# A change to a kernel

A Trainium2 kernel in raw Bass. Each change is traced through the code before it is run; then its result is given, and at the end why.

## The inputs

From the reference program:

~~~python
D_MODEL = 1024
BATCH = 1
SEQ = 2048
DEPTH = 1
D_MIX = D_MODEL
HG_HEADS = 4
HG_DK = 128
HG_DV = 128
HG_WIDTH = HG_HEADS * HG_DV
HG_CHUNK = 64
AT_HEADS = 8
AT_HEAD_DIM = 64
AT_WIDTH = AT_HEADS * AT_HEAD_DIM
DILATED_PATTERNS = ((128, 1), (512, 4), (2048, 16))
ATT_BLOCK = 128
ROPE_THETA = 10000.0
NORM_EPS = 1e-6
IN_SPLITS = (HG_HEADS * HG_DK, HG_HEADS * HG_DK, HG_WIDTH, HG_WIDTH,
             AT_WIDTH, AT_WIDTH, AT_WIDTH, AT_WIDTH)
IN_COLS = sum(IN_SPLITS)
kernel_name = "hgrn2_dilated_attn_parallel_hybrid"
_drawn_inputs = setup_inputs
def setup_inputs(seed: int = 0) -> dict:
    key = jax.random.key(seed)
    ks = jax.random.split(key, 8)
    x = jax.random.normal(ks[0], (BATCH, SEQ, D_MODEL), jnp.float32)
    norm_w = 1.0 + 0.02 * jax.random.normal(ks[1], (DEPTH, D_MODEL), jnp.float32)
    w_in = jax.random.normal(ks[2], (DEPTH, D_MODEL, IN_COLS), jnp.float32) * D_MODEL ** -0.5
    hgrn_lb_logits = 0.5 * jax.random.normal(ks[3], (DEPTH + 1, HG_HEADS * HG_DK), jnp.float32)
    hg_norm_w = 1.0 + 0.02 * jax.random.normal(ks[4], (DEPTH, HG_HEADS * HG_DV), jnp.float32)
    w_out = jax.random.normal(ks[5], (DEPTH, D_MIX, D_MODEL), jnp.float32) * D_MIX ** -0.5
    final_norm_w = 1.0 + 0.02 * jax.random.normal(ks[6], (D_MODEL,), jnp.float32)
    return {"x": x, "norm_w": norm_w, "w_in": w_in, "hgrn_lb_logits": hgrn_lb_logits,
            "hg_norm_w": hg_norm_w, "w_out": w_out, "final_norm_w": final_norm_w}
def setup_inputs(seed=0):
    import zlib
    import numpy as np
    out = dict(_drawn_inputs(seed))
    spreads = {}
    factors = {'norm_w': 4.613, 'hgrn_lb_logits': 2.71, 'hg_norm_w': 7.514, 'final_norm_w': 2.738}
    for name, (base, spread) in spreads.items():
        noise = np.random.default_rng([zlib.crc32(name.encode()), seed]).standard_normal(out[name].shape)
        drawn = base * np.exp(spread * noise) if base else spread * noise
        out[name] = __import__('jax').numpy.asarray(drawn.astype(out[name].dtype))
    for name, factor in factors.items():
        out[name] = (out[name] * factor).astype(out[name].dtype)
    return out
~~~

## The kernel

This version passes the check below. Parts that the changes do not touch are left out, as marked.

~~~python
import itertools
from contextlib import ExitStack
import numpy as np
import concourse.bass as bass
from concourse import mybir
F32 = mybir.dt.float32
F32R = mybir.dt.float32r
I32 = mybir.dt.int32
ALU = mybir.AluOpType
ACT = mybir.ActivationFunctionType
P = 128
SEQ, D = 2048, 1024
KT_N = D // P
TILES = SEQ // P
HG_UNITS, AT_UNITS = 4, 4
DENSE = HG_UNITS
AT_BLOCKS = AT_UNITS * 4
AT_TILES = AT_UNITS * 16
HG_PIECES = 4 * (2 * HG_UNITS + 3)
GC = 256
# ... lines 21 to 23 left out
NEAR_SLOTS = 3
FAR_SLOTS = 6
AT_SLOTS = 3
MX_SLOTS = 4
BLOCKS = 4
BT = SEQ // BLOCKS
# ... lines 30 to 47 left out
    return sum(k == kind for k, _ in HG_STEPS[:HG_STEPS.index(("T", tile))])
# ... lines 49 to 55 left out
def filler_bank(kind, n):
    if n == 0 and kind != "Z":
        return 0 if kind == "A" else 7
    index = 3 * n + {"A": -1, "B": 0, "Z": 4}[kind]
    return 7 if index % 2 else 0
# ... lines 61 to 65 left out
    runs, kk, many = [], 0, tile // CH % BLOCKS + 1
    while kk < many:
        run = min(many - kk, FAR_SLOTS - far_slot(tile, kk) % FAR_SLOTS)
# ... lines 69 to 73 left out
def build(nc, x, w_groups, w_units, w_out, norm_w, gate_g, lb_logits, final_w, rope, near_mask, far_mask, tri_masks, out):
# ... lines 75 to 80 left out
    with ExitStack() as ctx:
        BASE = 1152
        def at(name, start, shape, dt=F32):
            return nc.alloc_sbuf_tensor_at(name, [P] + list(shape), dt, offset=BASE + 4 * start)
        def sem(name):
            return ctx.enter_context(nc.semaphore(name))
        bank = [ctx.enter_context(nc.psum_tensor(f"bank{i}", [P, 512], F32)) for i in range(8)]
        U_HI, U_LO, W_AT, STAGE, IDENT, SG, VG, ROOM_AT, NW = 0, 16384, 32768, 40960, 41984, 42112, 42368, 42880, 57040
        ROOM = NW - ROOM_AT
        u_hi = at("u_hi", U_HI, [KT_N, SEQ], F32R)
        u_lo = at("u_lo", U_LO, [KT_N, SEQ], F32R)
# ... lines 92 to 94 left out
        ident = at("ident", IDENT, [P])
# ... lines 96 to 131 left out
        p.at = r.at - 2 * CH * GC - 2 * CH
        xt = [p.take(D) for _ in range(2)]
        p2 = Room()
        p2.at = (3 * P + 2 * HG_UNITS + 2 + 3 * HG_UNITS + 16 + (HG_UNITS + 1) * P + P)
# ... lines 136 to 147 left out
        def take(name, shape, dt=F32):
            where = spot[0]
# ... lines 150 to 155 left out
        r1, _ = take("r1", [BT])
        t2, t2_at = take("t2", [BT])
        t3, _ = take("t3", [BT])
        turned = [at("turned0", t1_at, [2, BT], F32R), at("turned1", t2_at, [2, BT], F32R)]
        tab, tab_at = take("tab", [2, BT])
        wide = at("wide", tab_at, [2, BT])
        far_v, _ = take("far_v", [FAR_SLOTS, P])
        near_v, _ = take("near_v", [NEAR_SLOTS, P])
        p_far, _ = take("p_far", [2, BT])
        far_m, _ = take("far_m", [BT])
        gate, _ = take("gate", [BT])
        st_near = [take(f"st_near{s}", [CH, 4])[0] for s in range(2)]
        st_far = [take(f"st_far{s}", [CH, 4])[0] for s in range(2)]
# ... lines 169 to 191 stand in the diff
        rstd_done, xn_done, xT_done = sem("rstd_done"), sem("xn_done"), sem("xT_done")
        un_done, uhi_done, ulo_done = sem("un_done"), sem("uhi_done"), sem("ulo_done")
        w_landed0, w_landed1, hi_done = sem("w_landed0"), sem("w_landed1"), sem("hi_done")
# ... lines 195 to 206 left out
        a_ready, b_ready, z_ready = sem("a_ready"), sem("b_ready"), sem("z_ready")
        a_read, b_read, th_done = sem("a_read"), sem("b_read"), sem("th_done")
        z_done, roped, qk_hi = sem("z_done"), sem("roped"), sem("qk_hi")
        qk_lo, ks_landed, tab_landed = sem("qk_lo"), sem("ks_landed"), sem("tab_landed")
        qd_landed = [sem(f"qd_landed{h}") for h in range(2)]
        mask_landed, s_ready, s_taken = sem("mask_landed"), sem("s_ready"), sem("s_taken")
        e_done, pt_mm, pt_near_far1 = sem("e_done"), sem("pt_mm"), sem("pt_near_far1")
        pt_far0, pv_mm, o_read = sem("pt_far0"), sem("pv_mm"), sem("o_read")
# ... lines 215 to 218 left out
        wt_read, comb_added, comb_done = sem("wt_read"), sem("comb_added"), sem("comb_done")
        comb_stored, wt_stored, wide_landed = sem("comb_stored"), sem("wt_stored"), sem("wide_landed")
        weighed, sin_done, k_first, k_second = sem("weighed"), sem("sin_done"), sem("k_first"), sem("k_second")
        wo_landed = [sem(f"wo_landed{s}") for s in range(8)]
        wo_hi_done, wo_lo_pool, wo_lo_dve = sem("wo_hi_done"), sem("wo_lo_pool"), sem("wo_lo_dve")
        fw_landed, mT_mm, mhi_done = sem("fw_landed"), sem("mT_mm"), sem("mhi_done")
        mlo_done, y_ready, hsum_done = sem("mlo_done"), sem("y_ready"), sem("hsum_done")
        hsq_done, frs_done, fin_done = sem("hsq_done"), sem("frs_done"), sem("fin_done")
        fin_stored = [sem("fin_stored0"), sem("fin_stored1")]
        xr_landed = [sem(f"xr_landed{i}") for i in range(MX_SLOTS)]
        mx_landed = [sem(f"mx_landed{i}") for i in range(MX_SLOTS)]
        at_landed = [sem(f"at_landed{i}") for i in range(AT_SLOTS)]
# ... lines 231 to 236 left out
        AHEAD = 12
        def fillers(tile, first, many):
            at_ = AHEAD + 6 * tile + first
            return fill[at_:at_ + many]
        def dst_of(piece):
# ... lines 242 to 245 left out
            if piece < HG_PIECES + 2:
                kind, half = 2, piece - HG_PIECES
            else:
                kind, half = divmod((piece - HG_PIECES - 2) % 6, 2)
# ... lines 250 to 253 left out
            cols = slice(P * kind, P * kind + P)
            return w_hi[1][:, rows, cols], w_lo[1][:, rows, cols], st_
        def gather_keys(queue, n, heads=(0, 1)):
            cols = slice((n % BLOCKS) * BT, (n % BLOCKS + 1) * BT)
            for h in heads:
                for z in range(2):
                    queue.dma_start(ks[h][64 * z:64 * z + 64, cols].bitcast(F32),
                                    turned[z][64 + 32 * h:96 + 32 * h, :, :].bitcast(F32)).then_inc(ks_landed, 16)
        def vz_bank(t, beside):
            return {"prologue": (bank[7], bank[0]), "hgrn": (bank[7], bank[4]), "dense": (bank[1], bank[2])}[beside][t % 2]
        def unit_pieces(v):
            first = HG_PIECES + 2 + 6 * (v - 1)
# ... lines 266 to 269 left out
        def _(sp):
            def after(semaphore, value):
                sp.wait_ge(semaphore, value)
                if not isinstance(value, int):
                    sp.sem_inc(passed_sp, 1)
# ... lines 275 to 345 left out
            def load_mixed(t):
                sp.dma_start(mx[t % MX_SLOTS][:, :], mixed_dram[t * P:(t + 1) * P, :]).then_inc(mx_landed[t % MX_SLOTS], 16)
            def load_residual(t):
                sp.dma_start(xr[t % MX_SLOTS][:, :], x[t * P:(t + 1) * P, :]).then_inc(xr_landed[t % MX_SLOTS], 16)
            def load_attended(t):
                sp.dma_start(at_in[t % AT_SLOTS][:, :, :],
                             at_dram.rearrange("(k p) s -> p k s", k=4)[:, :, t * P:(t + 1) * P]).then_inc(at_landed[t % AT_SLOTS], 16)
# ... lines 353 to 406 left out
            def store_weights(n):
                after(wt_read, n + 1)
                sp.dma_start(wt_dram[n].rearrange("f h (c t) -> (f h c) t", c=CH), wide[0:16, 0, 0:P]).then_inc(wt_stored, 16)
            def widen_weights(n):
                after(wt_stored, 16 * (n + 1))
                for h in range(2):
# ... lines 413 to 418 stand in the diff
                n, i = divmod(T, CH)
                v, g = divmod(n, BLOCKS)
# ... lines 421 to 425 left out
                if i == 2 and n + 1 < AT_BLOCKS:
# ... lines 427 to 432 left out
                if i == 3 and n + 1 < AT_BLOCKS:
                    after(s_ready, 3 * T + 2)
                    gather_queries(n + 1, 1)
                    if g == 3:
                        after(s_ready, 3 * T + 3)
                        gather_keys(sp, n + 1, (1,))
                if i == 3 and n + 2 < AT_BLOCKS:
                    after(b_read, n + 2)
                    if n >= 1:
                        after(comb_stored, 16 * n)
                    load_table(n + 2)
                if v + 1 < AT_UNITS and (g, i) in ((1, 2), (2, 0), (2, 3)):
# ... lines 445 to 454 stand in the diff
                if T >= 1:
                    after(pv_mm, T)
                    load_far(T)
                    if T == 2 * TILES - 2:
                        for z in range(2):
                            after(vg_stored[z], (DENSE + 2) * 128)
                    if T + 1 < AT_TILES:
                        load_near(T + 1)
                if i == 3:
                    after(e_done, 4 * T + 4)
# ... lines 465 to 478 stand in the diff
                after(mlo_done, t + 1 - AT_SLOTS)
                load_attended(t)
# ... lines 481 to 495 stand in the diff
                after(fin_done, t + 1)
                sp.dma_start(out[t * P:(t + 1) * P, :], hh[t % 2][:, :]).then_inc(fin_stored[t % 2], 16)
            after(fin_stored[0], TILES // 2 * 16)
            after(fin_stored[1], TILES // 2 * 16)
        @block.tensor
        def _(pe):
            def split_matmuls(dst, lhs_hi, lhs_lo, rhs_hi, rhs_lo, tiles=range(KT_N)):
                for k in tiles:
                    nc.tensor.matmul(dst, lhs_hi(k), rhs_hi(k), start=(k == 0), stop=False)
                    nc.tensor.matmul(dst, lhs_hi(k), rhs_lo(k), start=False, stop=False)
                    last = nc.tensor.matmul(dst, lhs_lo(k), rhs_hi(k), start=False, stop=(k == KT_N - 1))
                return last
            def phase1_tile(U, t, beside):
                if t == 0:
                    pe.wait_ge(lo_done, U * 8 + 4)
                if t >= 2:
                    pe.wait_ge(sig_done, U * 16 + (t - 1))
                if beside == "hgrn" and t % 2:
                    pe.wait_ge(kt_read, U * 4 + (blocks_before("M", t) - BLOCKS + ONE))
# ... lines 515 to 595 left out
            def filler_matmuls(kind, n, part):
                v, b = divmod(n, BLOCKS)
                bk = bank[filler_bank(kind, n)]
                if part == 0:
                    if kind == "A":
                        pe.wait_ge(lo_done, HG_PIECES - 4 if v == 0 else unit_pieces(v)[2])
                        if n >= 1:
                            pe.wait_ge(a_read, 1)
                        if n >= 2:
                            pe.wait_ge(b_read, n)
                    elif kind == "B":
                        pe.wait_ge(lo_done, HG_PIECES - 4 if v == 0 else unit_pieces(v)[4])
                        if n >= 1:
                            pe.wait_ge(b_read, 1)
                        if n >= 2:
                            pe.wait_ge(z_done, n - 1)
                    else:
                        pe.wait_ge(lo_done, HG_PIECES + 2 if v == 0 else unit_pieces(v)[5] + 1)
                        pe.wait_ge(a_read, min(n + 2, AT_BLOCKS))
                        if n + 1 == AT_BLOCKS:
                            pe.wait_ge(b_read, AT_BLOCKS)
                sl = slice(b * BT, (b + 1) * BT)
                if kind == "Z":
                    wh, wl = z_hi[:, :, :], z_lo[:, :, :]
                else:
                    cols = slice(0, P) if kind == "A" else slice(P, GC)
                    wh, wl = w_hi[1][:, :, cols], w_lo[1][:, :, cols]
                k = part
                yield nc.tensor.matmul(bk[:, :], wh[:, k, :], u_hi[:, k, sl], start=(k == 0), stop=False)
                yield nc.tensor.matmul(bk[:, :], wh[:, k, :], u_lo[:, k, sl], start=False, stop=False)
                last = nc.tensor.matmul(bk[:, :], wl[:, k, :], u_hi[:, k, sl], start=False, stop=(k == KT_N - 1))
                if k == KT_N - 1:
                    last.then_inc({"A": a_ready, "B": b_ready, "Z": z_ready}[kind], 1)
                yield last
# ... lines 630 to 635 stand in the diff
            for kind in "AB":
                for part in range(PARTS):
                    filler(kind, 0, part)
            for t in range(TILES):
                phase1_tile(DENSE + 1, t, "dense")
            for kind, n, part in fill[0:AHEAD]:
                filler(kind, n, part)
# ... lines 643 to 650 left out
            def scores(T, beside):
                n, j = divmod(T, CH)
                v, g = divmod(n, BLOCKS)
                lo = P if T % TILES == 0 else 0
                if j == 0:
                    pe.wait_ge(ks_landed, 64 * (n + 1))
                if T == 0:
                    pe.wait_ge(sig_done, (DENSE + 2) * 16)
                q = [qd[(2 * n + h) % Q_SLOTS] for h in range(2)]
                if T >= 1:
                    pe.wait_ge(s_taken, 4 * T - 2)
                for h in range(2):
                    if j == 0:
                        pe.wait_ge(qd_landed[h], 32 * (n + 1))
                    dst = bank[1][:, h * 2 * P + lo:(h + 1) * 2 * P]
                    for z in range(2):
                        last = nc.tensor.matmul(dst, q[h][:, z, j * P:(j + 1) * P], key_tiles(h, T), start=(z == 0), stop=(z == 1))
                last.then_inc(s_ready, 1)
                for h in range(2):
                    if T >= 1:
                        pe.wait_ge(s_taken, 4 * T - 1 + h)
                    keys = ks[h][:, :].rearrange("p (b c m) -> p c b m", b=BLOCKS, c=CH)[:, j, 0:g + 1, :]
                    for z in range(2):
                        last = nc.tensor.matmul(bank[2 + h][:, 0:P * (g + 1)], q[h][:, z, j::CH], keys, start=(z == 0), stop=(z == 1))
                        if z == 1:
                            last.then_inc(s_ready, 1)
                        next(beside, None)
                for _ in beside:
                    pass
# ... lines 680 to 726 left out
            def turn_weights(n):
                pe.wait_ge(wts_ready, n + 1)
                pe.wait_ge(pt_far0, 4 * (n + 1))
# ... lines 730 to 779 stand in the diff
                act.wait_ge(w_landed[i % 2], n * 32 + 16 * (i // 2 + 1))
                nc.scalar.copy(w_hi[slot][:, 2 * i:2 * i + 2, :], stage[i % 2][:, :, :]).then_inc(hi_done, 1)
            def split_unit_hi(piece):
                hi, _, raw = dst_of(piece)
                act.wait_ge(w_landed[piece % 2], 16 * (piece // 2 + 1))
                nc.scalar.copy(hi, raw).then_inc(hi_done, 1)
            def phase1_tile(U, t, beside):
                vz = vz_bank(t, beside)
                act.wait_ge(vz_ready, U * 16 + (t + 1))
                if not (isinstance(U, int) and U == 0 and t < 2):
                    act.wait_ge(vg_stored[t % 2], U * 128 + 16 * (t // 2))
                if isinstance(U, int) and U >= HG_UNITS:
                    nc.scalar.copy(vg_tile[t % 2][:, :], vz[:, 0:GC]).then_inc(sig_done, 1)
# ... lines 793 to 795 left out
                if t in SPLIT_AT.get(beside, ()):
                    if beside == "hgrn":
                        act.wait_ge(f_ready, U * 4)
                    split_hi(2 * U + 1, SPLIT_AT[beside].index(t), 1)
            for step in range(TILES + 4):
                if step < TILES:
# ... lines 802 to 804 left out
                    nc.scalar.activation(xsq, xt[step % X_SLOTS], ACT.Square,
                                         accum_out=ss[:, step:step + 1]).then_inc(xsq_done, 1)
# ... lines 807 to 869 left out
            def exps(T, far):
# ... lines 871 to 873 left out
                for h in range(2):
# ... lines 875 to 877 left out
                    nc.scalar.activation(buf, buf, ACT.Exp, scale=-1.0, bias=stt[:, j, h:h + 1],
                                         accum_out=stt[:, j, 2 + h:3 + h]).then_inc(e_done, 1)
            def take_near(T):
                act.wait_ge(pt_mm, 3 * T + 1)
                act.wait_ge(pv_mm, T)
                if T % TILES == 0:
                    nc.scalar.copy(pT[0][:, 1, :], bank[4][:, P:2 * P])
                    nc.scalar.copy(pT[0][:, 3, :], bank[4][:, 3 * P:4 * P]).then_inc(pt_near_far1, 1)
                else:
                    nc.scalar.copy(pT[0][:, :, :].rearrange("p a b -> p (a b)"), bank[4][:, :]).then_inc(pt_near_far1, 1)
            def take_far1(T):
# ... lines 889 to 891 left out
                nc.scalar.copy(pT[2][:, 0:g + 1, :].rearrange("p a b -> p (a b)"), bank[4][:, 0:P * (g + 1)]).then_inc(pt_near_far1, 1)
            def take_output(T):
# ... lines 894 to 899 left out
                half = 2 * P * (T % 2)
                nc.scalar.copy(o_nf[:, :, j * P:(j + 1) * P], bank[6][:, half:half + 2 * P].rearrange("p (f t) -> p f t", f=2)).then_inc(o_read, 1)
# ... lines 902 to 904 left out
                nc.scalar.activation(eb[:, :, :], eb[:, :, :], ACT.Exp).then_inc(exp_comb, 1)
            def out_weights_hi(j):
# ... lines 907 to 917 stand in the diff
                    take_far1(T - 1)
                if T < AT_TILES:
                    exps(T, 1)
                if i == 0 and 1 <= n < AT_BLOCKS:
# ... lines 922 to 940 stand in the diff
                    z = ((1, 3), (2, 0), (3, 2)).index((g, i))
                    if z < 2:
                        act.wait_ge((a_ready, b_ready)[z], 4 * v + 4)
                    else:
# ... lines 945 to 967 stand in the diff
                pool.wait_ge(hi_done, n * 4 + (i + 1))
                nc.gpsimd.tensor_tensor(w_lo[slot][:, 2 * i:2 * i + 2, :], stage[i % 2][:, :, :],
                                        w_hi[slot][:, 2 * i:2 * i + 2, :].bitcast(F32), ALU.subtract)\
                    .then_inc(lo_done, 1)
            def split_unit_lo(piece):
                hi, lo, raw = dst_of(piece)
                pool.wait_ge(hi_done, piece + 1)
                nc.gpsimd.tensor_tensor(lo, raw, hi.bitcast(F32), ALU.subtract).then_inc(lo_done, 1)
            def phase1_tile(U, t, beside):
                z = vg_tile[t % 2][:, P:GC]
                if not (isinstance(U, int) and U >= HG_UNITS):
                    pool.wait_ge(sig_done, U * 16 + (t + 1))
                    nc.gpsimd.tensor_tensor(z, z, sg_tile[t % 2][:, :], ALU.mult).then_inc(gate_done, 1)
                    pool.wait_ge(gate_done, U * 16 + (t + 1))
                    nc.gpsimd.tensor_tensor(z, z, g_cur, ALU.mult).then_inc(gated, 1)
                if t in SPLIT_AT[beside]:
                    split_lo(2 * U + 1, SPLIT_AT[beside].index(t), 1)
            nc.gpsimd.memset(ident[:, :], 0.0).then_inc(pool_step, 1)
# ... lines 986 to 1009 left out
            def hg_unit(u):
                for kind, b in HG_STEPS:
# ... lines 1012 to 1022 left out
                    elif kind == "K":
# ... lines 1024 to 1026 left out
                        nc.gpsimd.tensor_scalar(kb, kb, omlb[:, 0:1], None, ALU.mult).then_inc(fk_ready, 1)
                    elif kind == "O":
# ... lines 1029 to 1034 left out
                        nc.gpsimd.tensor_scalar(rs_o, ms_o, 1.0 / P, EPS, ALU.mult, ALU.add).then_inc(rs_half, 1)
# ... lines 1036 to 1042 left out
            for i in range(4):
                split_lo(2 * DENSE + 2, i, 0)
            def classes(ap):
# ... lines 1046 to 1051 stand in the diff
                nc.gpsimd.tensor_tensor(r1[64:128, :].rearrange("p (c m) -> p c m", c=CH), classes(t1[64:128, :]), classes(t3[64:128, :]),
                                        ALU.subtract).then_inc(k_first, 1)
            def keys_second(n):
                pool.wait_ge(b_read, n + 1)
                pool.wait_ge(k_first, n + 1)
                nc.gpsimd.tensor_tensor(t3[64:128, :].rearrange("p (c m) -> p c m", c=CH), classes(t1[64:128, :]), classes(t2[64:128, :]),
                                        ALU.add).then_inc(k_second, 1)
                pool.wait_ge(k_second, n + 1)
            def combine(n):
                pool.wait_ge(wide_landed, 32 * (n + 1))
                pool.wait_ge(o_read, 4 * (n + 1))
                nc.gpsimd.tensor_tensor(wide[:, 0, :], wide[:, 0, :], o_nf[:, 0, :], ALU.mult).then_inc(weighed, 1)
                far = wide[:, 1, :].rearrange("p (m c) -> p m c", c=CH)
                nc.gpsimd.tensor_tensor(far, far, o_nf[:, 1, :].rearrange("p (c m) -> p m c", c=CH), ALU.mult).then_inc(weighed, 1)
                pool.wait_ge(weighed, 2 * n + 2)
# ... lines 1067 to 1073 stand in the diff
            split_unit_lo(HG_PIECES + 1)
            split = HG_PIECES + 2
            def out_weights_lo(j):
                pool.wait_ge(wo_hi_done, j + 1)
                rows = slice(2 * (j % 4), 2 * (j % 4) + 2)
                nc.gpsimd.tensor_tensor(wo_lo[j // 4][:, rows, :], wo_raw[j // 4][:, rows, :], wo_hi[j // 4][:, rows, :].bitcast(F32),
                                        ALU.subtract).then_inc(wo_lo_pool, 1)
            for T in range(AT_TILES + 1):
# ... lines 1082 to 1090 left out
                if i == 0 and n + 1 < AT_BLOCKS:
                    keys_first(n + 1, split)
                if i == 1 and n + 1 < AT_BLOCKS and not (v + 1 < AT_UNITS and g == 2):
# ... lines 1094 to 1101 stand in the diff
                pool.wait_ge(hsq_done, t + 1)
                nc.gpsimd.tensor_scalar(ms_f[:, t:t + 1], ms_f[:, t:t + 1], 1.0 / D, EPS, ALU.mult, ALU.add).then_inc(pool_step, 1)
# ... lines 1104 to 1110 stand in the diff
            count = [0]
            def tick(ins):
                count[0] += 1
# ... lines 1114 to 1121 left out
            def tt(dst, a_, b_, op=ALU.mult):
                return nc.vector.tensor_tensor(dst, a_, b_, op)
# ... lines 1124 to 1299 left out
            def rope_a(n):
# ... lines 1301 to 1306 left out
                bk = bank[filler_bank("A", n)][:, :]
# ... lines 1308 to 1311 left out
            def rope_first(n):
                dve.wait_ge(b_ready, n + 1)
                dve.wait_ge(a_read, n + 1)
                bk = bank[filler_bank("B", n)][:, :]
# ... lines 1316 to 1318 left out
            def rope_second(n):
                bk = bank[filler_bank("B", n)][:, :]
# ... lines 1321 to 1329 left out
            def lows(T, far):
# ... lines 1331 to 1333 left out
                for h in range(2):
# ... lines 1335 to 1342 left out
                    nc.vector.tensor_tensor_reduce(out=dst, in0=src, in1=msk, scale=1.0, scalar=3e38, op0=ALU.add, op1=ALU.min,
                                                   accum_out=stt[:, j, h:h + 1]).then_inc(s_taken, 1)
# ... lines 1345 to 1349 left out
            def differences(n):
# ... lines 1351 to 1358 left out
                tt(eb[:, :, :], top[:, :, :], far[:, :, 0:2], ALU.subtract).then_inc(diff_done, 1)
# ... lines 1360 to 1373 left out
            def take_weights(n):
                dve.wait_ge(wt_mm, n + 1)
                if n >= 1:
                    dve.wait_ge(comb_stored, 16 * n)
                nc.vector.tensor_copy(wide[0:16, 0, 0:P], bank[5][0:16, 0:P]).then_inc(wt_read, 1)
            def out_weights_lo(j):
                dve.wait_ge(wo_hi_done, j + 1)
# ... lines 1381 to 1386 stand in the diff
            queries_keys_lo(0)
            dve.wait_ge(mask_landed, 32)
            dve.wait_ge(vz_ready, (DENSE + 2) * 16)
            for T in range(AT_TILES):
# ... lines 1391 to 1394 left out
                if i == 0 and n + 1 < AT_BLOCKS:
                    rope_a(n + 1)
                if i == 1 and n + 1 < AT_BLOCKS:
                    rope_second(n + 1)
                if i == 1 and n >= 1:
# ... lines 1400 to 1408 stand in the diff
                lows(T, 0)
                if T >= 1:
                    take_far0(T - 1)
                lows(T, 1)
                if i == 0 and n >= 1:
                    differences(n - 1)
                if i == 0 and n + 1 < AT_BLOCKS:
# ... lines 1416 to 1456 stand in the diff
    ang = (np.arange(SEQ, dtype=np.float32)[:, None] * inv[None, :]).astype(np.float32)
    rope = np.stack([np.cos(ang), np.sin(ang)], 0).astype(np.float32).reshape(2, BLOCKS, BT, half).transpose(1, 3, 0, 2)
    rope = np.concatenate([rope * np.float32(s) for s in (-(HD ** -0.5), -(HD ** -0.5), 1.0, 1.0)], 1)
    qi = np.arange(P)[:, None]
    dist = qi + P - np.arange(2 * P)[None, :]
    near = np.where((dist >= 0) & (dist <= 128), 0.0, -MASKED).astype(np.float32)
# ... lines 1463 to 1473 left out
def kernel(x, norm_w, w_in, hgrn_lb_logits, hg_norm_w, w_out, final_norm_w):
# ... lines 1475 to 1480 left out
    for U in range(HG_UNITS):
# ... lines 1482 to 1484 left out
    for v in range(AT_UNITS):
# ... lines 1486 to 1488 left out
        if v == 0:
            first = np.concatenate(kinds[:2], 1)
# ... lines 1491 to 1513 left out
~~~

## The check

Each version is built for the chip and then run in the instruction-level simulator with its race detector on. The run must end, and the outputs must be finite and agree with the reference within bounds. A version can fail by a data race, a semaphore race, a deadlock, NaN or inf, wrong values, a read of memory that it has not written, or a refusal by the build. The simulator fills memory that was never written with NaN and refuses most reads of bytes that still belong to an earlier tile. The race detector takes semaphore waits and drains, with what follows from them, as order. Queue order serves between TensorE's matmuls and transposes, except in the row-tile case below; on another engine it does not order a compute instruction's write after an earlier compute instruction's read, whatever the distance. It also counts as data races, when nothing orders them, two engines on one PSUM bank and 32-partition quadrant, reads included; two matmuls from different row tiles of one tiling mode into one bank and quadrant; and two Pool instructions in which different Q7 cores both read or both write the same 16 partitions, the cores being counted from each operand's start partition. A wait on an engine's compute instruction covers its earlier compute instructions. Most reads of SBUF or PSUM bytes last written under another tensor's name are refused, padding included.

## Change 1, to the kernel above

~~~diff
--- before.py
+++ after.py
@@ -169,23 +169,30 @@
         st_farn = [take(f"st_farn{s}", [CH, 4])[0] for s in range(2)]
         top, ea, eb, den, tsum = (take(s, [CH, 2])[0] for s in ("top", "ea", "eb", "den", "tsum"))
         w16, _ = take("w16", [2, 2, CH])
-        wo_hi = [at(f"wo_hi{s}", U_HI + 4096 * s, [KT_N, 512], F32R) for s in range(2)]
-        wo_lo = [at(f"wo_lo{s}", U_HI + 8192 + 4096 * s, [KT_N, 512], F32R) for s in range(2)]
-        wo_raw = [at(f"wo_raw{s}", U_HI + 8192 + 4096 * s, [KT_N, 512]) for s in range(2)]
-        spot2 = [U_LO]
+        u_raw = at("u_raw", U_LO, [KT_N, SEQ])
+        wo_hi = [u_hi[:, :, 512 * s:512 * s + 512] for s in range(2)]
+        wo_lo = [u_lo[:, :, 512 * s:512 * s + 512] for s in range(2)]
+        wo_raw = [u_raw[:, :, 512 * s:512 * s + 512] for s in range(2)]
+        strips = iter([U + SEQ * k + D + 512 * z for U in (U_HI, U_LO) for k in range(KT_N) for z in range(2)])
         def late(name, shape, dt=F32):
-            where = spot2[0]
-            spot2[0] += int(np.prod(shape))
-            assert spot2[0] <= W_AT, spot2[0]
-            return at(name, where, shape, dt)
+            where = [next(strips) for _ in range(int(np.prod(shape)) // 512)]
+            assert where[-1] - where[0] < D
+            return at(name, where[0], shape, dt)
         mT_hi = [late(f"mT_hi{s}", [KT_N, P], F32R) for s in range(2)]
         mT_lo = [late(f"mT_lo{s}", [KT_N, P], F32R) for s in range(2)]
-        at_in = [late(f"at_in{s}", [4, P]) for s in range(AT_SLOTS)]
-        mx = [late(f"mx{s}", [D // 2]) for s in range(MX_SLOTS)]
         xr = [late(f"xr{s}", [D]) for s in range(MX_SLOTS)]
         hh = [late(f"hh{s}", [D]) for s in range(2)]
         hsq, fw = late("hsq", [D]), late("fw", [D])
-        ms_f, rs_f, o_half = late("ms_f", [TILES]), late("rs_f", [TILES]), late("o_half", [1])
+        at_in = [late(f"at_in{s}", [4, P]) for s in range(AT_SLOTS)]
+        mx = [late(f"mx{s}", [D // 2]) for s in range(MX_SLOTS)]
+        last_gate = late("last_gate", [BT])
+        ms_f, rs_f, o_half = at("ms_f", STAGE, [TILES]), at("rs_f", STAGE + TILES, [TILES]), at("o_half", STAGE + 2 * TILES, [1])
+        def gate_of(n):
+            return last_gate[:, :] if n == AT_BLOCKS - 1 else gate[:, :]
+        def y_bank(t, half):
+            return ((bank[0], bank[7]) if t == 0 or t % 2 else (bank[3], bank[6]))[half]
+        def turn_bank(t):
+            return (bank[0], bank[7])[t] if t < 2 else bank[1 + t % 2]
         const_ready, tri_landed, lb_landed = sem("const_ready"), sem("tri_landed"), sem("lb_landed")
         lb_step, lb_ready, g_landed = sem("lb_step"), sem("lb_ready"), sem("g_landed")
         x_landed0, x_landed1, xsq_done = sem("x_landed0"), sem("x_landed1"), sem("xsq_done")
@@ -413,6 +420,7 @@
                     sp.dma_start(wide[HD * h:HD * h + HD, :, :], wt_dram[n, :, h, :][None, :, :].to_broadcast([HD, 2, BT]))\
                         .then_inc(wide_landed, 16)
             def load_out_weights(j):
+                after(z_ready, AT_BLOCKS - 3 + j // 4)
                 rows = slice(2 * (j % 4), 2 * (j % 4) + 2)
                 sp.dma_start(wo_raw[j // 4][:, rows, :], w_out[j // 4, :, rows, :]).then_inc(wo_landed[j], 16)
             for T in range(AT_TILES):
@@ -445,10 +453,19 @@
                     z = ((1, 2), (2, 0), (2, 3)).index((g, i))
                     load_unit_piece(unit_pieces(v + 1)[2 * z])
                     load_unit_piece(unit_pieces(v + 1)[2 * z + 1])
-                if n == AT_BLOCKS - 1 and i < 2:
+                if AT_TILES - 13 <= T < AT_TILES - 5:
+                    load_out_weights(T - (AT_TILES - 13))
+                if T == AT_TILES - 4:
                     after(z_ready, AT_BLOCKS)
-                    for j in range(4 * i, 4 * i + 4):
-                        load_out_weights(j)
+                    after(comb_stored, 16 * (AT_BLOCKS - 3))
+                    for t in range(2):
+                        load_mixed(t)
+                        load_attended(t)
+                    load_residual(0)
+                if T == AT_TILES - 3:
+                    load_residual(1)
+                    load_mixed(2)
+                    load_attended(2)
                 if i == 2 and n >= 1:
                     after(comb_done, n)
                     store_output(n - 1)
@@ -465,14 +482,11 @@
                     sp.dma_start(stat_dram[n].rearrange("(i w) -> i w", i=P),
                                  st_far[n % 2][:, :, :].rearrange("p a b -> p (a b)")).then_inc(stat_stored, 16)
                 if T == AT_TILES - 2:
-                    after(z_ready, AT_BLOCKS)
                     sp.dma_start(fw[:, :], final_w).then_inc(fw_landed, 16)
-                    for t in range(MX_SLOTS):
-                        load_mixed(t)
-                        load_residual(t)
-            after(comb_stored, 16 * (AT_BLOCKS - 3))
-            for t in range(AT_SLOTS):
-                load_attended(t)
+                    load_mixed(3)
+                    load_residual(2)
+                if T == AT_TILES - 1:
+                    load_residual(3)
             load_far_stats(AT_BLOCKS - 1)
             for t in range(AT_SLOTS, TILES):
                 after(comb_stored, 16 * (AT_BLOCKS - 3 + t // CH))
@@ -481,15 +495,15 @@
                 if t >= MX_SLOTS:
                     after(mT_mm, t + 1 - MX_SLOTS)
                     load_mixed(t)
-                    after(hsum_done, t + 1 - MX_SLOTS)
+                    after(hsum_done, 2 * (t + 1 - MX_SLOTS))
                     load_residual(t)
                     z = t - MX_SLOTS
                     after(fin_done, z + 1)
                     sp.dma_start(out[z * P:(z + 1) * P, :], hh[z % 2][:, :]).then_inc(fin_stored[z % 2], 16)
-                if t == AT_SLOTS + 2:
+                if t == AT_SLOTS + 3:
                     store_weights(AT_BLOCKS - 1)
                     widen_weights(AT_BLOCKS - 1)
-                if t == AT_SLOTS + 4:
+                if t == AT_SLOTS + 5:
                     after(comb_done, AT_BLOCKS)
                     store_output(AT_BLOCKS - 1)
             for t in range(TILES - MX_SLOTS, TILES):
@@ -630,6 +644,50 @@
             def filler(kind, n, part):
                 for _ in filler_matmuls(kind, n, part):
                     pass
+            def output_matmuls(t, half, k):
+                if k == 0:
+                    pe.wait_ge(mlo_done, t + 1)
+                    if t == 0:
+                        pe.wait_ge(wo_lo_pool, 2 * half + 2)
+                        pe.wait_ge(wo_lo_dve, 2 * half + 2)
+                        if half == 1:
+                            pe.wait_ge(mlo_done, 2)
+                    elif t == 1:
+                        pe.wait_ge(hsum_done, half + 1)
+                    elif t == 2:
+                        pe.wait_ge(s_taken, 4 * AT_TILES)
+                        pe.wait_ge(o_read, AT_TILES)
+                    else:
+                        pe.wait_ge(hsum_done, 2 * (t - 2) + half + 1)
+                bk = y_bank(t, half)
+                yield nc.tensor.matmul(bk[:, :], mT_hi[t % 2][:, k, :], wo_hi[half][:, k, :], start=(k == 0), stop=False)
+                yield nc.tensor.matmul(bk[:, :], mT_hi[t % 2][:, k, :], wo_lo[half][:, k, :], start=False, stop=False)
+                last = nc.tensor.matmul(bk[:, :], mT_lo[t % 2][:, k, :], wo_hi[half][:, k, :], start=False, stop=(k == KT_N - 1))
+                if k == KT_N - 1:
+                    last.then_inc(y_ready, 1)
+                yield last
+            out_fill = [(t, half, k) for t, half in ((0, 0), (0, 1), (1, 0)) for k in range(KT_N)]
+            def between(T, first, many):
+                if T <= AT_TILES - 4:
+                    return itertools.chain.from_iterable(filler_matmuls(*f) for f in fillers(T, first, many))
+                at_ = 6 * (T - (AT_TILES - 3)) + first - 2
+                return itertools.chain.from_iterable(output_matmuls(*f) for f in out_fill[max(at_, 0):at_ + many])
+            def run(matmuls):
+                for _ in matmuls:
+                    pass
+            def mixed_transposes(t):
+                pe.wait_ge(mx_landed[t % MX_SLOTS], 16 * (t // MX_SLOTS + 1))
+                if t == 0:
+                    pe.wait_ge(z_done, AT_BLOCKS - 1)
+                elif t == 1:
+                    pe.wait_ge(z_done, AT_BLOCKS)
+                elif t < 4:
+                    pe.wait_ge(s_taken, 4 * AT_TILES)
+                else:
+                    pe.wait_ge(mlo_done, t - 1)
+                for k in range(4):
+                    last = nc.tensor.transpose(turn_bank(t)[:, k * P:(k + 1) * P], mx[t % MX_SLOTS][:, k * P:(k + 1) * P], ident[:, :])
+                last.then_inc(mT_mm, 1)
             pe.wait_ge(out_done0, HG_UNITS * 2 + ONE)
             pe.wait_ge(out_done1, HG_UNITS * 2 + ONE)
             pe.wait_ge(sig_done, HG_UNITS * 16 + 16)
@@ -730,50 +788,33 @@
                 nc.tensor.matmul(bank[5][0:16, 0:P], w16[:, :, :, :].rearrange("p f h c -> p (f h c)"), ident[:, :],
                                  start=True, stop=True).then_inc(wt_mm, 1)
             for T in range(AT_TILES):
-                scores(T, itertools.chain.from_iterable(filler_matmuls(*f) for f in fillers(T, 0, 2)))
+                scores(T, between(T, 0, 2))
                 if T % CH == 1 and T > CH:
                     turn_weights(T // CH - 1)
                 if T >= 1:
                     turn_near_far0(T - 1)
-                for f in fillers(T, 2, 2):
-                    filler(*f)
+                run(between(T, 2, 2))
                 if T >= 1:
                     turn_far1(T - 1)
-                for f in fillers(T, 4, 2):
-                    filler(*f)
+                run(between(T, 4, 2))
                 if T >= 1:
                     weigh(T - 1)
+                if T in (AT_TILES - 4, AT_TILES - 3):
+                    mixed_transposes(T - (AT_TILES - 4))
+            run(between(AT_TILES, 0, 2))
             turn_near_far0(AT_TILES - 1)
+            run(between(AT_TILES, 2, 2))
             turn_far1(AT_TILES - 1)
+            run(between(AT_TILES, 4, 4))
             weigh(AT_TILES - 1)
-            def mixed_transposes(t):
-                pe.wait_ge(mx_landed[t % MX_SLOTS], 16 * (t // MX_SLOTS + 1))
-                if t >= 2:
-                    pe.wait_ge(mlo_done, t - 1)
-                for k in range(4):
-                    last = nc.tensor.transpose(bank[1 + t % 2][:, k * P:(k + 1) * P], mx[t % MX_SLOTS][:, k * P:(k + 1) * P], ident[:, :])
-                last.then_inc(mT_mm, 1)
-            pe.wait_ge(s_taken, 4 * AT_TILES)
-            pe.wait_ge(o_read, AT_TILES)
-            pe.wait_ge(z_done, AT_BLOCKS)
-            pe.wait_ge(b_read, AT_BLOCKS)
-            mixed_transposes(0)
-            for t in range(TILES):
+            for t in range(1, TILES):
                 if t + 1 < TILES:
                     mixed_transposes(t + 1)
-                if t == 2:
+                if t == 3:
                     turn_weights(AT_BLOCKS - 1)
-                pe.wait_ge(mlo_done, t + 1)
-                if t >= 2:
-                    pe.wait_ge(hsum_done, t - 1)
-                for n in range(2):
-                    if t == 0:
-                        pe.wait_ge(wo_lo_pool, 2 * n + 2)
-                        pe.wait_ge(wo_lo_dve, 2 * n + 2)
-                    yb = ((bank[3], bank[6]), (bank[7], bank[0]))[t % 2][n]
-                    last = split_matmuls(yb[:, :], lambda k: mT_hi[t % 2][:, k, :], lambda k: mT_lo[t % 2][:, k, :],
-                                         lambda k: wo_hi[n][:, k, :], lambda k: wo_lo[n][:, k, :])
-                last.then_inc(y_ready, 1)
+                for half in range(1 if t == 1 else 0, 2):
+                    for k in range(KT_N):
+                        run(output_matmuls(t, half, k))
         @block.scalar
         def _(act):
             def split_hi(n, i, slot):
@@ -907,11 +948,22 @@
                 act.wait_ge(wo_landed[j], 16)
                 rows = slice(2 * (j % 4), 2 * (j % 4) + 2)
                 nc.scalar.copy(wo_hi[j // 4][:, rows, :], wo_raw[j // 4][:, rows, :]).then_inc(wo_hi_done, 1)
+            def mixed_hi(t):
+                act.wait_ge(at_landed[t % AT_SLOTS], 16 * (t // AT_SLOTS + 1))
+                if t >= 2:
+                    act.wait_ge(y_ready, 2 * (t - 1))
+                nc.scalar.copy(mT_hi[t % 2][:, 4:8, :], at_in[t % AT_SLOTS][:, :, :])
+                act.wait_ge(mT_mm, t + 1)
+                nc.scalar.copy(mT_hi[t % 2][:, 0:4, :].rearrange("p a b -> p (a b)"), turn_bank(t)[:, :]).then_inc(mhi_done, 1)
             for T in range(AT_TILES + 1):
                 n, i = divmod(T, CH)
                 v, g = divmod(n, BLOCKS)
                 if T >= 1:
                     take_near(T - 1)
+                if i == 3 and g == 3 and n + 1 < AT_BLOCKS:
+                    act.wait_ge(s_ready, 3 * T + 3)
+                    act.wait_ge(qk_lo, n + 2)
+                    gather_keys(nc.scalar, n + 1, (0,))
                 if T < AT_TILES:
                     exps(T, 0)
                 if T >= 1:
@@ -922,19 +974,15 @@
                     exp_differences(n - 1)
                 if i == 1 and n + 1 < AT_BLOCKS:
                     queries_keys_hi(n + 1)
-                if i == 2:
+                if i == (0 if n == AT_BLOCKS - 1 else 2) and T < AT_TILES:
                     act.wait_ge(z_ready, n + 1)
-                    if n >= 1:
+                    if 1 <= n < AT_BLOCKS - 1:
                         act.wait_ge(comb_done, n)
-                    nc.scalar.activation(gate[:, :], bank[filler_bank("Z", n)][:, :], ACT.Tanh, scale=0.5).then_inc(th_done, 1)
+                    nc.scalar.activation(gate_of(n), bank[filler_bank("Z", n)][:, :], ACT.Tanh, scale=0.5).then_inc(th_done, 1)
                 for z in {0: (T - 1,), 1: (), 2: (T - 2, T - 1), 3: (T - 1,)}[i]:
                     if z >= 0:
                         take_output(z)
                 if i == 2 and g != 3:
-                    act.wait_ge(qk_lo, n + 2)
-                    gather_keys(nc.scalar, n + 1, (0,))
-                if i == 3 and g == 3 and n + 1 < AT_BLOCKS:
-                    act.wait_ge(s_ready, 3 * T + 3)
                     act.wait_ge(qk_lo, n + 2)
                     gather_keys(nc.scalar, n + 1, (0,))
                 if v + 1 < AT_UNITS and (g, i) in ((1, 3), (2, 0), (3, 2)):
@@ -945,23 +993,19 @@
                         act.wait_ge(z_ready, 4 * v + 4)
                     split_unit_hi(unit_pieces(v + 1)[2 * z])
                     split_unit_hi(unit_pieces(v + 1)[2 * z + 1])
-                for j in {AT_TILES - 3: (0,), AT_TILES - 2: (1, 2), AT_TILES - 1: (3, 4), AT_TILES: (5, 6, 7)}.get(T, ()):
-                    out_weights_hi(j)
-            for t in range(TILES + 2):
-                if t == 1:
+                if AT_TILES - 11 <= T < AT_TILES - 3:
+                    out_weights_hi(T - (AT_TILES - 11))
+                if T in (AT_TILES - 4, AT_TILES - 3):
+                    mixed_hi(T - (AT_TILES - 4))
+            for t in range(2, TILES + 2):
+                if t == 3:
                     exp_differences(AT_BLOCKS - 1)
                 if t < TILES:
-                    act.wait_ge(at_landed[t % AT_SLOTS], 16 * (t // AT_SLOTS + 1))
-                    if t >= 2:
-                        act.wait_ge(y_ready, t - 1)
-                    nc.scalar.copy(mT_hi[t % 2][:, 4:8, :], at_in[t % AT_SLOTS][:, :, :])
-                    act.wait_ge(mT_mm, t + 1)
-                    nc.scalar.copy(mT_hi[t % 2][:, 0:4, :].rearrange("p a b -> p (a b)"), bank[1 + t % 2][:, :]).then_inc(mhi_done, 1)
-                if t >= 2:
-                    act.wait_ge(hsum_done, t - 1)
-                    if t >= 3:
-                        act.wait_ge(hsq_done, t - 2)
-                    nc.scalar.activation(hsq[:, :], hh[t % 2][:, :], ACT.Square, accum_out=ms_f[:, t - 2:t - 1]).then_inc(hsq_done, 1)
+                    mixed_hi(t)
+                act.wait_ge(hsum_done, 2 * (t - 1))
+                if t >= 3:
+                    act.wait_ge(hsq_done, t - 2)
+                nc.scalar.activation(hsq[:, :], hh[t % 2][:, :], ACT.Square, accum_out=ms_f[:, t - 2:t - 1]).then_inc(hsq_done, 1)
         @block.gpsimd
         def _(pool):
             def split_lo(n, i, slot):
@@ -1046,6 +1090,8 @@
                 return ap.rearrange("p (m c) -> p c m", c=CH)
             def keys_first(n, pieces):
                 pool.wait_ge(lo_done, pieces)
+                if n == AT_BLOCKS - 1:
+                    pool.wait_ge(wo_lo_pool, 2)
                 if n >= 3:
                     pool.wait_ge(comb_done, n - 2)
                 pool.wait_ge(sin_done, n + 1)
@@ -1067,7 +1113,7 @@
                 nc.gpsimd.tensor_tensor(wide[:, 0, :], wide[:, 0, :], wide[:, 1, :], ALU.add).then_inc(comb_added, 1)
                 pool.wait_ge(z_done, n + 1)
                 pool.wait_ge(comb_added, n + 1)
-                nc.gpsimd.tensor_tensor(wide[:, 0, :], wide[:, 0, :], gate[:, :], ALU.mult).then_inc(comb_done, 1)
+                nc.gpsimd.tensor_tensor(wide[:, 0, :], wide[:, 0, :], gate_of(n), ALU.mult).then_inc(comb_done, 1)
             keys_first(0, HG_PIECES)
             keys_second(0)
             split_unit_lo(HG_PIECES)
@@ -1094,8 +1140,8 @@
                     keys_second(n + 1)
                 if i == 1 and n >= 1:
                     combine(n - 1)
-                for j in {AT_TILES - 2: (0,), AT_TILES - 1: (2,), AT_TILES: (4, 6)}.get(T, ()):
-                    out_weights_lo(j)
+                if AT_TILES - 11 <= T < AT_TILES - 3 and T % 2:
+                    out_weights_lo(T - (AT_TILES - 11))
             nc.gpsimd.memset(o_half[:, :], -0.5).then_inc(pool_step, 1)
             own += 1
             for t in range(TILES):
@@ -1104,7 +1150,7 @@
                 own += 1
                 pool.wait_ge(pool_step, own)
                 nc.gpsimd.tensor_tensor(rs_f[:, t:t + 1], ms_f[:, t:t + 1], o_half[:, :], ALU.pow).then_inc(frs_done, 1)
-                if t == 2:
+                if t == 3:
                     combine(AT_BLOCKS - 1)
         @block.vector
         def _(dve):
@@ -1381,6 +1427,18 @@
                 rows = slice(2 * (j % 4), 2 * (j % 4) + 2)
                 tt(wo_lo[j // 4][:, rows, :], wo_raw[j // 4][:, rows, :], wo_hi[j // 4][:, rows, :].bitcast(F32), ALU.subtract)\
                     .then_inc(wo_lo_dve, 1)
+            def mixed_lo(t):
+                dve.wait_ge(mhi_done, t + 1)
+                tt(mT_lo[t % 2][:, 4:8, :], at_in[t % AT_SLOTS][:, :, :], mT_hi[t % 2][:, 4:8, :].bitcast(F32), ALU.subtract)
+                tt(mT_lo[t % 2][:, 0:4, :].rearrange("p a b -> p (a b)"), turn_bank(t)[:, :],
+                   mT_hi[t % 2][:, 0:4, :].rearrange("p a b -> p (a b)").bitcast(F32), ALU.subtract).then_inc(mlo_done, 1)
+            def residual(z, q):
+                dve.wait_ge(y_ready, 2 * z + q + 1)
+                dve.wait_ge(xr_landed[z % MX_SLOTS], 16 * (z // MX_SLOTS + 1))
+                if z >= 2:
+                    dve.wait_ge(fin_stored[z % 2], 16 * (z // 2))
+                cols = slice(512 * q, 512 * q + 512)
+                tt(hh[z % 2][:, cols], y_bank(z, q)[:, :], xr[z % MX_SLOTS][:, cols], ALU.add).then_inc(hsum_done, 1)
             rope_a(0)
             rope_first(0)
             rope_second(0)
@@ -1400,9 +1458,11 @@
                     take_weights(n - 1)
                 if i == 2 and n + 1 < AT_BLOCKS:
                     queries_keys_lo(n + 1)
-                if i == 3:
+                if T == AT_TILES - 3:
+                    mixed_lo(0)
+                if i == (1 if n == AT_BLOCKS - 1 else 3):
                     dve.wait_ge(th_done, n + 1)
-                    nc.vector.scalar_tensor_tensor(out=gate[:, :], in0=gate[:, :], scalar=1.0, in1=bank[filler_bank("Z", n)][:, :],
+                    nc.vector.scalar_tensor_tensor(out=gate_of(n), in0=gate_of(n), scalar=1.0, in1=bank[filler_bank("Z", n)][:, :],
                                                    op0=ALU.add, op1=ALU.mult).then_inc(z_done, 1)
                 if i == 0 and n >= 2:
                     dve.wait_ge(stat_stored, 16 * (n - 1))
@@ -1416,41 +1476,31 @@
                     rope_first(n + 1)
                 if i == 0 and n >= 1:
                     mix_weights(n - 1)
-                if T == AT_TILES - 1:
-                    out_weights_lo(1)
-                    out_weights_lo(3)
+                if T == AT_TILES - 2:
+                    mixed_lo(1)
+                    residual(0, 0)
+                if AT_TILES - 11 <= T < AT_TILES - 3 and T % 2 == 0:
+                    out_weights_lo(T - (AT_TILES - 11))
             take_far0(AT_TILES - 1)
-            out_weights_lo(5)
-            out_weights_lo(7)
-            for t in range(TILES + 2):
+            residual(0, 1)
+            for t in range(2, TILES + 2):
                 if t < TILES:
-                    dve.wait_ge(mhi_done, t + 1)
-                    tt(mT_lo[t % 2][:, 4:8, :], at_in[t % AT_SLOTS][:, :, :], mT_hi[t % 2][:, 4:8, :].bitcast(F32), ALU.subtract)
-                    tt(mT_lo[t % 2][:, 0:4, :].rearrange("p a b -> p (a b)"), bank[1 + t % 2][:, :],
-                       mT_hi[t % 2][:, 0:4, :].rearrange("p a b -> p (a b)").bitcast(F32), ALU.subtract).then_inc(mlo_done, 1)
-                if t >= 1 and t - 1 < TILES:
-                    z = t - 1
-                    dve.wait_ge(y_ready, z + 1)
-                    dve.wait_ge(xr_landed[z % MX_SLOTS], 16 * (z // MX_SLOTS + 1))
-                    if z >= 2:
-                        dve.wait_ge(fin_stored[z % 2], 16 * (z // 2))
+                    mixed_lo(t)
+                if t - 1 < TILES:
                     for q in range(2):
-                        yb = ((bank[3], bank[6]), (bank[7], bank[0]))[z % 2][q]
-                        last = tt(hh[z % 2][:, 512 * q:512 * q + 512], yb[:, :], xr[z % MX_SLOTS][:, 512 * q:512 * q + 512], ALU.add)
-                    last.then_inc(hsum_done, 1)
-                if t == 0:
+                        residual(t - 1, q)
+                if t == 2:
                     differences(AT_BLOCKS - 1)
-                if t == 1:
+                if t == 3:
                     mix_weights(AT_BLOCKS - 1)
-                if t == 2:
+                if t == 4:
                     take_weights(AT_BLOCKS - 1)
-                if t >= 2:
-                    z = t - 2
-                    dve.wait_ge(frs_done, z + 1)
-                    if z == 0:
-                        dve.wait_ge(fw_landed, 16)
-                    nc.vector.scalar_tensor_tensor(out=hh[z % 2][:, :], in0=hh[z % 2][:, :], scalar=rs_f[:, z:z + 1], in1=fw[:, :],
-                                                   op0=ALU.mult, op1=ALU.mult).then_inc(fin_done, 1)
+                z = t - 2
+                dve.wait_ge(frs_done, z + 1)
+                if z == 0:
+                    dve.wait_ge(fw_landed, 16)
+                nc.vector.scalar_tensor_tensor(out=hh[z % 2][:, :], in0=hh[z % 2][:, :], scalar=rs_f[:, z:z + 1], in1=fw[:, :],
+                                               op0=ALU.mult, op1=ALU.mult).then_inc(fin_done, 1)
 def constants():
     half = HD // 2
     inv = (np.float32(1.0) / np.power(np.float32(10000.0), np.arange(half, dtype=np.float32) / np.float32(half))).astype(np.float32)
~~~

### Trace

1. Hunks in order. Constants: AT_TILES = 64, AT_BLOCKS = 16, BT = 512, and CH = 4, as `4 * (n + 1)` in `combine` implies.
- Allocation: `wo_hi`, `wo_lo` become columns 0:1024 of `u_hi`, `u_lo`. `wo_raw` goes through a new name `u_raw` over `u_lo`. Late buffers move to strips in columns 1024:2048. New `last_gate`. `ms_f`, `rs_f`, `o_half` move to STAGE. New `y_bank`, `turn_bank`.
- SP: weight loads at T = 51..58 behind `z_ready`; mixed, attended and residual loads from T = 60; `hsum_done` doubled; tail stores one trip later.
- PE: `output_matmuls` interleaved from T = 61; `y_ready` counts halves; four tail waits removed.
- ACT: `mixed_hi`; `gather_keys` earlier; Tanh of block 15 at T = 60; `out_weights_hi` at T = 53..60.
- Pool: a new wait in `keys_first(15)`; `out_weights_lo` at odd T; tail `combine` at t = 3.
- DVE: `mixed_lo`, `residual`; gate of block 15 at T = 61; `out_weights_lo` at even T.

2. Strips. There are 2 x 8 x 2 = 32. Use: mT_hi 4, mT_lo 4, xr 8, which ends the U_HI set of 16. Then hh 4, hsq 2, fw 2, at_in 3, mx 4, last_gate 1, again 16. Two-strip buffers start at even positions, so they are contiguous and the assert holds.

3. Are `u` columns overwritten while fillers read them? Block n reads columns (n % 4) x 512. From `3 * n + {"A": -1, "B": 0, "Z": 4}`, the fill order is B(n), Z(n-1), A(n+1). With 8 parts a group, the position is 8 x (index - 2). Z15 has index 49, compacted to 47 because A16 and B16 do not exist, so the list has 368 entries. `12 + 6T` puts Z12 at T = 48.67..50, Z13 ending at T = 54, Z14 ending at T = 58, Z15 ending early in T = 59. Load j = 0..3 waits `z_ready` 13 (Z12, the last reader of columns 0:512). Load j = 4..7 waits 14 (Z13, last reader of 512:1024). ACT's write of `wo_hi` follows `wo_landed`, so it is covered too. The late loads at T = 60 wait `after(z_ready, AT_BLOCKS)`. Closed.

4. Names. The DMA writes under `u_raw` and ACT reads under `u_raw`. `wo_lo` is written under `u_lo` from `u_raw` and read by PE under `u_lo`. Columns 1024:2048 are not read under `u_hi`/`u_lo` after Z15. `mT_hi` and `mT_lo` are written in both row halves before PE reads them. `last_gate` is written by Tanh, then read.

5. Split of the output weights. ACT does j = T - 53. Pool at T = 53, 55, 57, 59 takes j = 0, 2, 4, 6; DVE at T = 54, 56, 58, 60 takes j = 1, 3, 5, 7. PE half 0 waits both counts at 2, covering j = 0..3; half 1 waits 4. The in-place write follows ACT's read through `wo_hi_done`. `keys_first(15)` runs at T = 56 and waits `wo_lo_pool` 2, issued at T = 55, which separates the 128-partition instruction from the 64:128 one. In `keys_first(14)` at T = 52 no `out_weights_lo` precedes. `keys_second` ends in its own `k_second` wait.

6. Banks 0 and 7. `filler_bank`: Z14 index 46, bank 0; B15 index 45, bank 7; Z15 bank 7; A15 index 44, bank 0.
- `mixed_transposes(0)` writes bank 0 behind `z_done` 15, DVE's read of Z14 at T = 59, itself behind `th_done`. A15 was read before Z14 began (`a_read`).
- `mixed_transposes(1)` writes bank 7 behind `z_done` 16, at DVE T = 61.
- y(0,0) into bank 0 waits `mlo_done` 1; `mixed_lo(0)` follows `mhi_done` 1.
- y(0,1) into bank 7 waits `mlo_done` 2.
- y(1,0) into bank 0 waits `hsum_done` 1; y(1,1) into bank 7 waits 2; t = 3 waits 3 and 4, the residuals of tile 1.
`out_fill` slices: T = 61 gives [0:0], [0:2], [2:4]; T = 62 gives 4..10; T = 63 gives 10..16; T = 64 gives [16:18], [18:20], [20:24]. All 24 entries run once.

7. Deadlock around T = 60..64?
- T = 60: ACT `mixed_hi(0)` needs `mT_mm` 1, issued by PE after `weigh(59)`, which needs no later ACT work. It also needs `at_landed`, behind `comb_stored` 208, the store of block 12 at T = 54.
- T = 61: DVE `mixed_lo(0)` precedes `lows(61)` and needs that `mixed_hi(0)`. PE needs `mlo_done` 1 after `turn_near_far0(60)`, which needs no later DVE work.
- T = 62 to 63: (0,0) ends in `between(62, 2, 2)`. Entry 8 in `between(62, 4, 2)` needs `mlo_done` 2, from DVE after `lows(62, 1)` and ACT `mixed_hi(1)` at T = 61. `residual(0, 0)` then needs `y_ready` 1, already given.
- `residual(0, 1)` needs `y_ready` 2, reached at the end of `between(63, 4, 2)`.
No cycle closes here.

8. Tail. SP at t = 3 waits `comb_stored` 208. `store_weights(15)` at t = 6 needs `wt_read` 16, from DVE t = 4 after `residual(3)`. PE `turn_weights` at t = 3 follows `mixed_transposes(4)`, with `mx` slot 0 reloaded at SP t = 4 behind `mT_mm` 1. SP t = 6 first waits `fin_done` 3, which DVE gives after `take_weights` at t = 4, needing `frs_done` 3 from Pool t = 2, before `combine`. Pool `combine(15)` at t = 3 needs `wide_landed` from SP t = 6. SP t = 7 waits `fin_done` 4, from `frs_done` 4, issued before `combine`. SP t = 8 waits `fin_done` 5, after `combine`, which can complete. The store at t = 8 precedes the need at t = 12. ACT `exp_differences(15)` at t = 3 needs DVE `differences` at t = 2, after `residual(1)`, needing `y_ready` 4, with no dependence on ACT t = 3. The waits inside those helpers are left out.

9. Removed PE waits. `s_taken` 256 now stands in `mixed_transposes(2)`, `(3)` and y(2), for banks 1, 2, 3. `o_read` 64 stands in y(2,0) for bank 6. `z_done` and `b_read` are covered by step 6.

10. `hh` reuse. `residual(z, q)` for z >= 2 waits `fin_stored`. ACT's Square waits `hsum_done` 2(t-1), both halves of tile t-2. `mixed_hi(2)` rewrites `mT_hi[0]` behind `y_ready` 2; DVE's read in `mixed_lo(0)` precedes that through PE. `mixed_lo(t)` inherits it through `mhi_done`.

11. Gate. Tanh(14) at T = 58 keeps `comb_done` 14. Block 15 writes `last_gate`, so the dropped wait has no reader to guard. Its bytes were read by Z15 as `u_lo`, and `z_ready` 16 orders that.

12. STAGE. `o_half` is written by Pool after its last `split_unit_lo`, many semaphore-linked steps earlier; `ms_f` is written by ACT behind `hsum_done`, after PE fillers that waited `lo_done`. The definition of `stage` and any later users of those 33 words are left out.

13. The moved `gather_keys` keeps both waits; `qk_lo` n+2 comes from DVE at i = 2, before it. `ks_landed` totals are unchanged.

14. Weighing. No printed line yields a certain fault. The riskiest new access is y(0,1) writing bank 7 after it held Z15 and tile 1's transposes; `pe.wait_ge(mlo_done, 2)` closes it. The remaining exposure is a Pool-to-Pool adjacency of `out_weights_lo` with partition-offset instructions, partly in omitted lines. The forecast is a pass.

Verdict before the run: it passes the check (chance of passing: 66 in 100).

### Result

The version passed the check. It also gave the right result on a Trainium2 chip.

## Why change 1 passed

A near version failed with a data race:

~~~text
RaceCondition: Serialization hazard (Pool instruction with Q7 core 4 reading SBUF partitions 64-79 then Pool instruction with Q7 core 0 reading SBUF partitions 64-79): the earlier instruction is Pool instruction #393 and engine Pool is only synchronized with Pool instructions through #391 when the current instruction issues; two Q7 cores both reading, or both writing, the same 16 SBUF partitions at the same time can corrupt data and hang the Pool engine (seen on trn2 hardware). Make the Pool engine wait for the earlier instruction's completion before it issues the current one.
Earlier instruction:
[cut]
~~~

From that version to this one:

~~~diff
--- before.py
+++ after.py
@@ -1091,4 +1091,6 @@
             def keys_first(n, pieces):
                 pool.wait_ge(lo_done, pieces)
+                if n == AT_BLOCKS - 1:
+                    pool.wait_ge(wo_lo_pool, 2)
                 if n >= 3:
                     pool.wait_ge(comb_done, n - 2)
~~~

The tightest place is the Pool queue. The change moves `out_weights_lo` to odd T from 53 to 59, among the `keys_first` instructions. `out_weights_lo` has no partition slice, so its operands start at partition 0 and core 4 reads partitions 64-79. `keys_first` reads `t1[64:128, :]`. By the check's rule, cores are counted from the operand's start partition, so core 0 reads 64-79 there. That is the pair of cores in the message; the instructions are likely `out_weights_lo(2)` at T = 55 and `keys_first(15)` at T = 56.

In the printed lines, the only Pool-on-Pool wait that the near version has there for certain is `pool.wait_ge(lo_done, pieces)`, plus `comb_done` 13. Both name instructions earlier than `out_weights_lo(2)`, which matches "only synchronized with Pool instructions through #391". The added `pool.wait_ge(wo_lo_pool, 2)` waits for j = 0 and j = 2, the two Pool splits issued by then. In the kernel before the change, Pool's `out_weights_lo` began at T = 62, after the last `keys_first`.

The Trainium skill, "GPSIMD Engine Reference", states that consecutive Pool instructions are no barrier between Q7 cores. The rule for two readers comes from the message and the check. The near version on a chip: not run. The other new hazard, y(0,1) writing bank 7, is closed by `pe.wait_ge(mlo_done, 2)`.

The trace in hindsight. Step 5 decided it: it tied `wo_lo_pool` 2 to the 128-partition instruction at T = 55 ahead of the 64:128 one. Step 14 ranked bank 7 as riskier, though it named the Pool adjacency as the remaining exposure.

Step 3's timings hold when read as boundaries. With position 8 x (index - 2), Z13 (index 43) ends at entry 336 = 12 + 6 x 54, so its last matmuls run in T = 53. Z14 (index 46, not compacted) ends at entry 360 = 12 + 6 x 58, so its last matmuls run in T = 57. The semaphore argument is unaffected.

Steps 3 (fill order), 8 (helper waits) and 12 (`stage`) rested on left-out lines. The pass settles those and the Pool adjacency for the simulator.

To carry over. When a Pool instruction is moved earlier in its queue, list its new neighbours and compare the start partitions of their operands. A full-partition Pool instruction next to one that starts at partition 64 needs a wait that covers the earlier one, or an explicit drain, when both read or both write the same 16 partitions, even when both only read those partitions.
